# A change to a kernel

A Trainium2 kernel in raw Bass. Each change is traced through the code before it is run; then its result is given, and at the end why.

## The inputs

From the reference program:

~~~python
D_MODEL = 1024
BATCH = 1
SEQ = 2048
DEPTH = 1
DEC_BATCH = 1
DEC_SEQ = 32
PAST_LEN = 1024
CHUNK = 64
PLE_DIM = 256
EPS = 1e-6
N_BRANCH = 3
A_HEAD_DIM = 64
A_HEADS = D_MODEL // 128
A_KV_HEADS = 2
A_WIDTH = A_HEADS * A_HEAD_DIM
A_KV_WIDTH = A_KV_HEADS * A_HEAD_DIM
IDX_HEADS = 4
IDX_DIM = 64
IDX_W_SCALE = (IDX_HEADS * IDX_DIM) ** -0.5
TOPK_MAX = 256
Q_BLOCK = 128
B_WIDTH = D_MODEL // 2
B_GROUPS = 4
B_CHUNK = 128
C_WIDTH = D_MODEL // 2
C_CONV = 31
SPLIT_WIDTHS = (A_WIDTH, A_KV_WIDTH, A_KV_WIDTH, IDX_HEADS * IDX_DIM, IDX_DIM, IDX_HEADS, A_WIDTH,
                2 * B_WIDTH, B_WIDTH, 2 * C_WIDTH, C_WIDTH, N_BRANCH * D_MODEL)
IN_COLS = sum(SPLIT_WIDTHS)
kernel_name = "hybrid_dsa_gmlp_conformer_stream_step"
_drawn_inputs = setup_inputs
def setup_inputs(seed: int = 0) -> dict:
    key = jax.random.key(seed)
    ks = jax.random.split(key, 32)
    f32 = jnp.float32
    def nrm(k, shape, scale):
        return jax.random.normal(k, shape, f32) * scale
    return {
        'x_prompt': nrm(ks[0], (BATCH, SEQ, D_MODEL), 1.0),
        'x_sample': nrm(ks[1], (DEC_BATCH, DEC_SEQ, D_MODEL), 1.0),
        'cache_k': nrm(ks[2], (DEPTH, DEC_BATCH, PAST_LEN, A_KV_HEADS, A_HEAD_DIM), 1.0),
        'cache_v': nrm(ks[3], (DEPTH, DEC_BATCH, PAST_LEN, A_KV_HEADS, A_HEAD_DIM), 1.0),
        'cache_idx_k': nrm(ks[4], (DEPTH, DEC_BATCH, PAST_LEN, IDX_DIM), 1.0),
        'state_conv': nrm(ks[5], (DEPTH, DEC_BATCH, C_CONV - 1, C_WIDTH), 0.5),
        'p_prompt': nrm(ks[6], (DEPTH, BATCH, SEQ, PLE_DIM), 1.0),
        'p_sample': nrm(ks[7], (DEPTH, DEC_BATCH, DEC_SEQ, PLE_DIM), 1.0),
        'norm_g': 1.0 + nrm(ks[8], (DEPTH, D_MODEL), 0.05),
        'w_in': nrm(ks[9], (DEPTH, D_MODEL, IN_COLS), D_MODEL ** -0.5),
        'gmlp_ln_g': 1.0 + nrm(ks[10], (DEPTH, B_WIDTH), 0.05),
        'gmlp_ln_b': nrm(ks[11], (DEPTH, B_WIDTH), 0.02),
        'gmlp_ws': nrm(ks[12], (DEPTH, B_GROUPS, B_CHUNK, B_CHUNK), B_CHUNK ** -0.5),
        'gmlp_bs': 1.0 + nrm(ks[13], (DEPTH, B_GROUPS, B_CHUNK), 0.05),
        'conv_w': nrm(ks[14], (DEPTH, C_CONV, C_WIDTH), C_CONV ** -0.5),
        'conv_b': nrm(ks[15], (DEPTH, C_WIDTH), 0.02),
        'conv_ln_g': 1.0 + nrm(ks[16], (DEPTH, C_WIDTH), 0.05),
        'conv_ln_b': nrm(ks[17], (DEPTH, C_WIDTH), 0.02),
        'w_branch_a': nrm(ks[18], (DEPTH, A_WIDTH, D_MODEL), A_WIDTH ** -0.5),
        'w_branch_b': nrm(ks[19], (DEPTH, B_WIDTH, D_MODEL), B_WIDTH ** -0.5),
        'w_branch_c': nrm(ks[20], (DEPTH, C_WIDTH, D_MODEL), C_WIDTH ** -0.5),
        'w_out': nrm(ks[21], (DEPTH, D_MODEL, D_MODEL), D_MODEL ** -0.5),
        'ple_norm_g': 1.0 + nrm(ks[22], (DEPTH, D_MODEL), 0.05),
        'w_ple_gate': nrm(ks[23], (DEPTH, D_MODEL, D_MODEL), D_MODEL ** -0.5),
        'w_ple': nrm(ks[24], (DEPTH, PLE_DIM, D_MODEL), PLE_DIM ** -0.5),
        'final_norm_g': 1.0 + nrm(ks[25], (D_MODEL,), 0.05),
    }
def setup_inputs(seed=0):
    import zlib
    import numpy as np
    out = dict(_drawn_inputs(seed))
    spreads = {}
    factors = {'gmlp_ln_b': 2.758,
     'gmlp_bs': 6.35,
     'conv_b': 8.0,
     'conv_ln_g': 5.398,
     'conv_ln_b': 26.67,
     'ple_norm_g': 23.915,
     'cache_k': 3.47}
    for name, (base, spread) in spreads.items():
        noise = np.random.default_rng([zlib.crc32(name.encode()), seed]).standard_normal(out[name].shape)
        drawn = base * np.exp(spread * noise) if base else spread * noise
        out[name] = __import__('jax').numpy.asarray(drawn.astype(out[name].dtype))
    for name, factor in factors.items():
        out[name] = (out[name] * factor).astype(out[name].dtype)
    return out
~~~

## The kernel

This version passes the check below. Parts that the changes do not touch are left out, as marked.

~~~python
from contextlib import ExitStack
import numpy as np
import concourse.bass as bass
import concourse.mybir as mybir
from concourse.alu_op_type import AluOpType as ALU
F32 = mybir.dt.float32
F32R = mybir.dt.float32r
BF16 = mybir.dt.bfloat16
I32 = mybir.dt.int32
I16 = mybir.dt.int16
U16 = mybir.dt.uint16
U8 = mybir.dt.uint8
ACT = mybir.ActivationFunctionType
AX = mybir.AxisListType
P = 128
D = 1024
KD = D // P
SEQ, DEC, PAST = 2048, 32, 1024
TILES = SEQ // P + 1
DT = TILES - 1
TOK = SEQ + DEC
SPAN = 416
EPS = 1e-6
HD = 64
HEADS, KVH, IH = 8, 2, 4
# ... lines 26 to 34 left out
SPANS = [(a, SPAN) for a in range(0, TOK, SPAN)]
# ... lines 36 to 42 left out
class Steps:
    def __init__(self, eng, sem):
        self.eng, self.sem, self.base, self.n = eng, sem, 0, 0
    def did(self, ins):
        ins.then_inc(self.sem, 1)
        self.n += 1
    def wait(self):
        self.eng.wait_ge(self.sem, self.base + self.n)
# ... lines 51 to 54 left out
    vec = steps.eng
# ... lines 56 to 66 left out
class Sbuf:
    def __init__(self, nc, at):
        self.nc, self.at = nc, at
    def __call__(self, name, shape, dt=F32):
        size = {F32: 4, F32R: 4, I32: 4, BF16: 2, I16: 2, U16: 2, U8: 1}[dt]
        n = int(np.prod(shape[1:])) * size
        n = (n + 31) // 32 * 32
        t = self.nc.alloc_sbuf_tensor_at(name, shape, dt, offset=self.at)
        self.at += n
        assert self.at <= self.nc.sbuf_usable_end, (name, self.at)
        return t
def f32(ap):
    return ap.bitcast(F32)
def at(t, n=P):
# ... lines 81 to 85 left out
def doubled(eng, dst, src, sem):
    eng.dma_start(dst[0:HD], src).then_inc(sem, 16)
    eng.dma_start(dst[HD:P], src).then_inc(sem, 16)
def stage_constants(c):
    pos, chunk = c.pos, c.chunk
    made, step = c.sem("c_made"), c.sem("c_step")
# ... lines 92 to 101 left out
LEFT = CONV - 1
# ... lines 103 to 105 left out
CW_SPAN = CONVS // 5
# ... lines 107 to 118 left out
HELD = [(0, 2), (2, 5)]
# ... lines 120 to 145 left out
    before = sum(len(scores_in(i, x)) for i in range(FIRST_SCORE[0], j + 1) for x in range(len(SPANS)) if (i, x) < (j, b))
# ... lines 147 to 159 left out
    at = (j - CONV_FROM) * len(SPANS) + b
# ... lines 161 to 163 left out
    at = int(u * UNIT_SPANS)
    return job_us(CONV_FROM + at // len(SPANS), at % len(SPANS))
MASKED = 1e30
PIECE = 512
# ... lines 168 to 180 left out
        self.fills, self.make, self.add = fills, make, add
def stage_select(c):
    nc, sb = c.nc, Sbuf(c.nc, c.after_convolve)
# ... lines 184 to 196 left out
    S = c.sem
# ... lines 198 to 208 left out
    def sync(sp):
# ... lines 210 to 219 left out
        def units(until):
# ... lines 221 to 270 left out
    def vector(vec):
# ... lines 272 to 279 left out
        def prepare(t):
            n = keys_of(t)
            lo = n - PIECE
# ... lines 283 to 295 left out
        def finish(t, threshold, off):
# ... lines 297 to 313 left out
            vec.scalar_tensor_tensor(out=K[:, n - PIECE:n], in0=iota[:], scalar=q_tail[:, edge(t):edge(t) + 1], in1=K[:, n - PIECE:n],
                                     op0=ALU.subtract, op1=ALU.max).then_inc(done[slot[t]], 1)
# ... lines 316 to 359 left out
def stage_gmlp(c):
    nc, sb = c.nc, Sbuf(c.nc, c.after_convolve)
    RING = 4
# ... lines 363 to 378 left out
    S = c.sem
# ... lines 380 to 391 left out
    def sync(sp, rest_of_units):
        c.wait_for_stored(sp, GATED_UNIT_STORED - 1)
        c.wait_for_selected(sp)
        sp.dma_start(w_raw[:], c.I["gmlp_ws"].rearrange("(g i) j -> i g j", g=4)).then_inc(const_full, 16)
        sp.dma_start(bias[:].rearrange("q g i -> q (g i)"),
                     c.I["gmlp_bs"].rearrange("g i -> (g i)").partition_broadcast(P)).then_inc(const_full, 16)
        sp.dma_start(ln_g[:], c.I["gmlp_ln_g"].partition_broadcast(P)).then_inc(const_full, 16)
        sp.dma_start(ln_b[:], c.I["gmlp_ln_b"].partition_broadcast(P)).then_inc(const_full, 16)
# ... lines 400 to 522 left out
        do(vec.scalar_tensor_tensor(out=tmp[:], in0=tmp[:], scalar=0.25, in1=tmp[:], op0=ALU.mult, op1=ALU.mult))
        do(vec.scalar_tensor_tensor(out=var[:], in0=var[:], scalar=1.0 / BW, in1=tmp[:], op0=ALU.mult, op1=ALU.add))
# ... lines 525 to 551 left out
def stage_swish(c):
    nc, sb = c.nc, Sbuf(c.nc, c.after_project)
    X = len(CONV_SPANS)
# ... lines 555 to 557 left out
    sb = Sbuf(nc, c.after_convolve)
# ... lines 559 to 564 left out
    sb = Sbuf(nc, c.after_keys)
    rstd, tmp = (sb(f"w_{n}", [P, CW_SPAN]) for n in ("rstd", "tmp"))
    YS = len(y)
    S = c.sem
# ... lines 569 to 577 left out
    LAST = (X - 1) * CW_SPAN
# ... lines 579 to 583 left out
    def load_gate(sp, x):
# ... lines 585 to 589 left out
        else:
            sp.dma_start(z[:, :, 0:PROMPT_LAST], gates[:, :, LAST:SEQ]).then_inc(z_full, 16)
            sp.dma_start(z[:, :, DEC_LAST:], gates[:, :, SEQ:TOK]).then_inc(z_full, 16)
    def store(sp, x):
# ... lines 594 to 597 left out
        else:
            sp.dma_start(dst[:, :, LAST:SEQ], src[:, :, 0:PROMPT_LAST]).then_inc(y_stored[x % YS], 16)
            sp.dma_start(dst[:, :, SEQ:TOK], src[:, :, DEC_LAST:]).then_inc(y_stored[x % YS], 16)
# ... lines 601 to 621 left out
    def total(pe, bank, values, sem):
        for s in range(4):
            last = pe.matmul(c.psum[:, bank, 0:CW_SPAN], ones[:], values[:, s, :], start=(s == 0), stop=(s == 3))
        last.then_inc(sem, 1)
# ... lines 626 to 653 left out
    def vector(vec):
# ... lines 655 to 658 left out
        def centre(x):
            vec.wait_ge(summed, x + 1)
            mean = c.psum[:, SUM, 0:CW_SPAN].unsqueeze(1).to_broadcast([P, 4, CW_SPAN])
            vec.tensor_tensor(y[x % YS][:], y[x % YS][:], mean, ALU.subtract).then_inc(centred, 1)
# ... lines 663 to 683 left out
        for n, bank in enumerate((5, 7)):
            vec.wait_ge(tail_turned, n + 1)
            vec.tensor_copy(tails[:, :, 2 * n * P:2 * (n + 1) * P].rearrange("q u (s n) -> q s u n", s=2),
                            c.psum[0:LEFT, bank, :].rearrange("q (s u n) -> q s u n", s=2, u=2)).then_inc(tail_copied, 1)
# ... lines 688 to 706 left out
def attend_loads(c):
    NV, HALF = PAST // P + 1, DT // 2
    row = lambda h: Sbuf(c.nc, max(c.after_project, c.scores_at + h * SEQ * 4 + 512 * 4))
# ... lines 710 to 712 left out
    sb = Sbuf(c.nc, c.keys_at)
# ... lines 714 to 720 left out
    def values(sp):
        for g in range(KVH):
            for u in range(2):
                sp.dma_start(c.cache[g][:, :, u, :],
                             c.I["cache_k"].rearrange("(t q g) d -> q t g d", q=P, g=KVH)[:, :, g, :]).then_inc(c.cache_full, 16)
# ... lines 726 to 729 left out
        sp.dma_start(c.vsraw[:, 0:NV - 1, :], c.I["cache_v"].rearrange("(t q g) d -> q t (g d)", q=P, g=KVH)).then_inc(c.vs_full, 16)
        sp.dma_start(c.vsraw[0:DEC, NV - 1, :], c.O["v_sample"].rearrange("(q g) d -> q (g d)", g=KVH)).then_inc(c.vs_full, 16)
    return Operands(keys, values)
def stage_convolve(c):
    nc, sb = c.nc, Sbuf(c.nc, c.after_project)
# ... lines 735 to 737 left out
    zeros, ones = sb("v_zeros", [P, LEFT]), sb("v_ones", [P, LEFT])
# ... lines 739 to 743 left out
    RING = 5
    product = [sb(f"v_product{r}", [P, CW_SPAN]) for r in range(RING)]
# ... lines 746 to 750 left out
    S = c.sem
# ... lines 752 to 759 left out
    def load(sp, u):
# ... lines 761 to 769 left out
        first = x * CW_SPAN - LEFT
# ... lines 771 to 800 left out
    def make(act, u, k):
# ... lines 802 to 814 left out
        if k == 0:
            act.activation(product[n % RING][:], x, ACT.Identity, scale=taps[:, 0:1], bias=taps[:, CONV:CONV + 1]).then_inc(made, 1)
        else:
            act.activation(product[n % RING][:], x, ACT.Identity, scale=taps[:, k:k + 1]).then_inc(made, 1)
    def add(pool, u, k):
# ... lines 820 to 826 left out
        if k in (1, 3):
# ... lines 828 to 830 left out
            pool.tensor_tensor(y[k // 2][:], product[(n - 1) % RING][:], product[n % RING][:], ALU.add).then_inc(added, 1)
        elif k >= 4:
            pool.wait_ge(made, n + 1)
            pool.wait_ge(added, u * ADDED + k - 3)
            pool.tensor_tensor(y[k % 2][:], y[k % 2][:], product[n % RING][:], ALU.add).then_inc(added, 1)
# ... lines 836 to 840 left out
    def load_parameters(sp):
        c.wait_for_early(sp)
        for row, name, n in ((0, "conv_w", CONV), (CONV, "conv_b", 1), (CONV + 1, "conv_ln_g", 1), (CONV + 2, "conv_ln_b", 1)):
            sp.dma_start(par[row:row + n, :], c.I[name]).then_inc(par_full, 16)
        sp.dma_start(state[:], c.I["state_conv"]).then_inc(par_full, 16)
# ... lines 846 to 856 left out
    def fills(pool):
        c.wait_for_early(pool)
        pool.memset(zeros[:], 0.0).then_inc(fills_made, 1)
# ... lines 860 to 863 left out
def stage_trunk(c):
    nc = c.nc
    sb = Sbuf(nc, c.after_hT)
    w_raw = sb("j_w", [P, KD, P])
    w_hi = [sb(f"j_whi{p}", [P, KD, P], F32R) for p in range(2)]
    w_lo = [sb(f"j_wlo{p}", [P, KD, P], F32R) for p in range(2)]
# ... lines 870 to 878 left out
    NS, NAT = PAST + DEC, HD + IH
# ... lines 880 to 884 left out
    S = c.sem
# ... lines 886 to 916 left out
    iqs_ready, product, relu_done, added = (S("i_" + n) for n in ("iqs_ready", "product", "relu_done", "added"))
# ... lines 918 to 924 left out
    IW_GROUPS = [(range(0, 7), 7), (range(7, 14), 5), (range(14, TILES), 6)]
# ... lines 926 to 939 left out
    c.wait_for_early = lambda eng: (eng.wait_ge(product, IH * len(parts(NS))), eng.wait_ge(nat_stored, 32))
# ... lines 941 to 944 left out
    def sync(sp):
        for t in range(TILES):
            if t >= XS:
                sp.wait_ge(normed, t - XS + 1)
            if t == DT:
                sp.dma_start(x_in[t % XS][0:DEC, :], c.I["x_sample"]).then_inc(x_full[t % XS], 16)
            else:
                sp.dma_start(x_in[t % XS][:], c.I["x_prompt"][at(t), :]).then_inc(x_full[t % XS], 16)
            if t == 3:
                sp.dma_start(g_rows[:], c.I["norm_g"].partition_broadcast(P)).then_inc(g_full, 16)
# ... lines 955 to 957 left out
        for u in range(2):
            sp.dma_start(cache[:, :, u, :], c.I["cache_idx_k"].rearrange("(t q) d -> q t d", q=P)).then_inc(cache_full, 16)
# ... lines 960 to 987 left out
        units = select.sync(sp)
# ... lines 989 to 993 left out
    def gpsimd(pool):
        zeros = c.zero[:].unsqueeze(1).to_broadcast([P, KD, P])
        def low(j):
            pool.wait_ge(w_hi_done, j + 1)
            pool.tensor_tensor(w_lo[j % 2][:], w_raw[:], f32(w_hi[j % 2][:]), ALU.subtract).then_inc(w_lo_done, 1)
        for j in range(2):
            pool.wait_ge(w_full, j * 16 + 16)
            pool.tensor_tensor(w_hi[j][:], w_raw[:], zeros, ALU.add).then_inc(w_hi_done, 1)
# ... lines 1002 to 1015 left out
    def scalar(act):
# ... lines 1017 to 1024 left out
        def high(j):
            act.wait_ge(w_full, 16 * j + 16)
            act.wait_ge(bank_full, finished(j - 2))
            act.copy(w_hi[j % 2][:], w_raw[:]).then_inc(w_hi_done, 1)
        def evacuate(j, b):
# ... lines 1030 to 1043 left out
            elif b in (1, 4):
                first, end = HELD[0 if b == 1 else 1]
# ... lines 1046 to 1048 left out
        def relu(n):
# ... lines 1050 to 1052 left out
            act.wait_ge(product, n + 1)
# ... lines 1054 to 1056 left out
        def natural_load(i):
            if i == 0:
                wait_for_stored(act, KV_STORED - 1)
                act.wait_ge(product, len(SCORE_UNITS))
# ... lines 1061 to 1125 left out
    def tensor(pe):
# ... lines 1127 to 1134 left out
        def score(n):
            i, t, x, a, w, h = SCORE_UNITS[n]
            hi, lo = (iks_hi, iks_lo) if t == DT else (ik_hi, ik_lo)
# ... lines 1138 to 1145 left out
            pe.matmul(c.psum[:, 5 + n % 3, 0:w], iqs[i % 2][:, h, :], lo[:, a:a + w], start=False, stop=True).then_inc(product, 1)
        def span(j, b):
# ... lines 1148 to 1161 left out
            bank, p = c.psum[:, bank_of(j, b), 0:SPAN], j % 2
# ... lines 1163 to 1178 left out
        def turn_index_keys(group):
            tiles, bank = IW_GROUPS[group]
# ... lines 1181 to 1214 left out
    def vector(vec):
        steps = Steps(vec, norm_steps)
        def root(tiles):
            cols = slice(tiles.start, tiles.stop)
            vec.wait_ge(squared, tiles.stop)
            steps.did_wait(vec.tensor_scalar(var[:, cols], ssq[:, cols], 1.0 / D, EPS, ALU.mult, ALU.add))
# ... lines 1221 to 1247 left out
        for dst, src in ((slice(0, PAST), cacheT), (slice(PAST, NS), new_ik[:])):
            steps.did_wait(vec.tensor_copy(iks_hi[:, dst], src))
            steps.did_wait(vec.tensor_tensor(iks_lo[:, dst], src, f32(iks_hi[:, dst]), ALU.subtract))
# ... lines 1251 to 1254 left out
        vec.tensor_tensor(ik_lo[:], f32(ik_lo[:]), f32(ik_hi[:]), ALU.subtract).then_inc(ik_ready, 1)
        for g, (tiles, bank) in enumerate(IW_GROUPS):
# ... lines 1257 to 1266 left out
        def split(i):
# ... lines 1268 to 1270 left out
            vec.tensor_tensor(iqs[p][HD:P], iq2[p][HD:P], f32(iqs[p][HD:P]), ALU.subtract).then_inc(iqs_ready, 1)
# ... lines 1272 to 1302 left out
def stage_attend(c):
    nc, sb = c.nc, Sbuf(c.nc, c.first)
    NS, NV = PAST + DEC, PAST // P + 1
    merge_buffers(c)
    QK, PT, PO = 2, (2, 3, 4, 7), (5, 6)
    RING = len(PT)
    k_hi, k_lo, ks_hi, ks_lo = ([sb(f"a_{n}{g}", [P, w], F32R) for g in range(KVH)]
                                for n, w in (("khi", SEQ), ("klo", SEQ), ("kshi", NS), ("kslo", NS)))
    v_p = sb("a_vp", [P, DT, KVH, P], F32R)
    v_s = sb("a_vs", [P, NV, KVH, P], F32R)
    nd = [sb(f"a_nd{p}", [P, SEQ]) for p in range(2)]
    kraw, vraw, vsraw, cache, new_k = c.kraw, c.vraw, c.vsraw, c.cache, c.new_k
    assert sb.at <= c.scores_at
    scores = Sbuf(nc, c.scores_at)
    L = [scores(f"a_l{h}", [P, SEQ]) for h in range(HEADS)]
    second = Sbuf(nc, c.m_o0_at)
    q2 = [b(f"a_q2{p}", [P, HEADS, P]) for p, b in enumerate((sb, second))]
    qs = [b(f"a_qs{p}", [P, HEADS, P], F32R) for p, b in enumerate((sb, second))]
    scale = sb("a_scale", [P, HEADS])
    pT_hi = [sb(f"a_pthi{u}", [P, 512], F32R) for u in range(RING)]
    pT_lo = [sb(f"a_ptlo{u}", [P, 512], F32R) for u in range(RING)]
    za = [sb(f"a_za{p}", [HD, HEADS, P]) for p in range(2)]
    oa = [sb(f"a_oa{p}", [HD, HEADS, P]) for p in range(2)]
    o_low = sb("a_olow", [HD, 512])
    factor = [sb(f"a_factor{g}", [HD, 512]) for g in range(KVH)]
    lows = sb("a_lows", [P, HEADS, 4])
# ... lines 1329 to 1335 stand in the diff
    cache_turned, hi_made = S("a_cache_turned"), S("a_hi_made")
    operands, late_steps, late_ready = S("a_operands"), S("a_late_steps"), S("a_late_ready")
    scale_set = S("a_scale_set")
    nd_full, q_full, za_full, q_scaled, q_hi, q_ready, o_done, stored = (
        [S(f"a_{n}{p}") for p in range(2)] for n in ("nd_full", "q_full", "za_full", "q_scaled", "q_hi", "q_ready", "o_done", "stored"))
    qk_full = S("a_qk_full")
    qk_read = [S(f"a_qk_read{b}") for b in range(QK)]
    po_read = [S(f"a_po_read{g}") for g in range(KVH)]
# ... lines 1344 to 1348 left out
    class Group:
        def __init__(self, n):
            self.n, self.t, self.g = n, n // KVH, n % KVH
            self.m, self.p, self.keys = self.t // 2, self.t % 2, keys_of(self.t)
            self.heads = range(4 * self.g, 4 * self.g + 4)
    groups = [Group(n) for n in range(TILES * KVH)]
    units = ring = keys = 0
    in_slot, weighed_in_slot = [0] * RING, [0] * RING
    for group in groups:
        group.units = []
        for h in group.heads:
            for s, (a, w) in enumerate(parts(group.keys)):
                group.units.append((h, s, a, w, units % QK, units // QK, units))
                units += 1
        group.tiles = []
# ... lines 1364 to 1368 left out
        group.shares = (u, in_slot[u], ring)
        in_slot[u], ring = in_slot[u] + 1, ring + 1
    last_prompt = groups[KVH * DT - 1]
    FREE, AHEAD = 3, 4
    for group in groups:
        group.due, group.exponentials = [[] for _ in group.tiles], [[] for _ in group.tiles]
    for group in groups[1:]:
# ... lines 1376 to 1386 left out
    def in_order(e):
        for unit in groups[0].units:
# ... lines 1389 to 1391 left out
        for group in groups:
# ... lines 1393 to 1407 left out
    def sync(sp):
        def load(t):
# ... lines 1410 to 1413 left out
            if m:
                sp.wait_ge(exp_done, HEADS * (t - 1))
            sp.dma_start(nd[p][:, 0:keys], c.ND_dram[t, :, 0:keys]).then_inc(nd_full[p], 16)
            if m:
                sp.wait_ge(factor_made, KVH * (t - 1))
            sp.dma_start(za[p][:, :, 0:real(t)], by_head(S_ZA)[:, :, at(t)]).then_inc(za_full[p], 16)
        def store(t):
            m, p = t // 2, t % 2
            sp.wait_ge(o_done[p], m * KVH + KVH)
            sp.dma_start(c.B_dram[0].rearrange("s q t -> (s q) t").rearrange("(h d) t -> d h t", d=HD)[:, :, at(t)],
                         oa[p][:, :, 0:real(t)]).then_inc(stored[p], 16)
        for t in range(TILES):
            load(t)
# ... lines 1427 to 1435 stand in the diff
            for k in range(4):
                sp.dma_start(c.m_rows[4 * (x - 1) + k][:], c.m_weight(x, k)).then_inc(c.m_row_full[x], 16)
        store(TILES - 1)
    def gpsimd(pool):
        for h in range(HEADS):
            pool.memset(scale[:, h:h + 1], -(HD ** -0.5) * 2.0 ** (h + 1)).then_inc(scale_set, 1)
        pool.wait_ge(scale_set, HEADS)
        scales = scale[:].unsqueeze(2).to_broadcast([P, HEADS, P])
        zeros = c.zero[:].unsqueeze(1).to_broadcast([P, HEADS, P])
        def split(t):
            m, p = t // 2, t % 2
            pool.wait_ge(q_full[p], m * 32 + 32)
            if t >= 2:
                pool.wait_ge(exp_done, HEADS * (t - 1))
            pool.tensor_tensor(q2[p][:], q2[p][:], scales, ALU.mult).then_inc(q_scaled[p], 1)
            pool.wait_ge(q_scaled[p], m + 1)
            pool.tensor_tensor(qs[p][:], q2[p][:], zeros, ALU.add).then_inc(q_hi[p], 1)
            pool.wait_ge(q_hi[p], m + 1)
            pool.tensor_tensor(qs[p][HD:P], q2[p][HD:P], f32(qs[p][HD:P]), ALU.subtract).then_inc(q_ready[p], 1)
# ... lines 1455 to 1463 left out
        def end(group):
# ... lines 1465 to 1467 left out
            pool.wait_ge(o_done[group.p], group.m * KVH + group.g + 1)
        def late_split(n):
            hi, lo, src, rows = late_splits[n]
            pool.wait_ge(k_full, 128)
            pool.wait_ge(vs_full, 32)
            zero = c.zero[0:rows]
            if len(src.shape) == 3:
                zero = zero.unsqueeze(2)
            pool.tensor_tensor(hi, src, zero.to_broadcast(list(src.shape)), ALU.add).then_inc(late_steps, 1)
            pool.wait_ge(late_steps, n + 1)
            pool.tensor_tensor(lo, src, f32(hi), ALU.subtract).then_inc(late_ready, 1)
            pool.wait_ge(late_ready, n + 1)
        def merge_weights(ks):
# ... lines 1481 to 1489 stand in the diff
        for group in groups:
            if group.n == 4:
                for n in range(len(late_splits)):
                    late_split(n)
            if group.g == 1 and group.t + 2 < TILES:
# ... lines 1495 to 1507 stand in the diff
    cacheT = [c.psum[:, 2 * g:2 * g + 2, :].rearrange("q b n -> q (b n)") for g in range(KVH)]
    splits = [(ks_hi[g][:, 0:PAST], ks_lo[g][:, 0:PAST], cacheT[g], (cache_turned, 1)) for g in range(KVH)]
    splits += [(k_hi[g][:], k_lo[g][:], kraw[g][:], (k_full, 128)) for g in range(KVH)]
    for g in range(KVH):
# ... lines 1512 to 1514 left out
    FIRST_KEYS, FIRST_VALUES = KVH + 1, 2 * KVH + 2
    late_splits = [(ks_hi[g][:, PAST:], ks_lo[g][:, PAST:], new_k[g][:], P) for g in range(KVH)]
    for g in range(KVH):
        for rows, tiles in ((P, slice(0, NV - 1)), (DEC, slice(NV - 1, NV))):
            dst = v_s[0:rows, tiles, g, :]
            late_splits.append((dst[:, :, 0:HD], dst[:, :, HD:P], vsraw[0:rows, tiles, g * HD:(g + 1) * HD], rows))
    def tensor(pe):
        pe.wait_ge(cache_full, 64)
        for g in range(KVH):
# ... lines 1524 to 1526 left out
        def turn(group, x):
            kt, w, u, nu, nk, n, _ = group.tiles[x]
            if x == 0:
                pe.wait_ge(exp_done, HEADS * group.t + 4 * group.g + 4)
            if nu:
                pe.wait_ge(pt_free[u], nu)
            for r, h in enumerate(group.heads):
                last = pe.transpose(c.psum[0:w, PT[u], r * P:(r + 1) * P], L[h][:, kt * P:kt * P + w], c.ident[:])
            last.then_inc(pt_full, 1)
        def share(group):
# ... lines 1537 to 1539 left out
            for r, h in enumerate(group.heads):
# ... lines 1541 to 1549 left out
        def unit(group, unit):
            h, s, a, w, b, nb, n = unit
            hi, lo = (ks_hi[group.g], ks_lo[group.g]) if group.t == DT else (k_hi[group.g], k_lo[group.g])
# ... lines 1553 to 1558 left out
            if nb:
                pe.wait_ge(qk_read[b], nb)
            pe.matmul(c.psum[:, b, 0:w], qs[group.p][:, h, :], hi[:, a:a + w], start=True, stop=False)
            pe.matmul(c.psum[:, b, 0:w], qs[group.p][:, h, :], lo[:, a:a + w], start=False, stop=True).then_inc(qk_full, 1)
# ... lines 1563 to 1580 left out
    def scalar(act):
        for hi, _, src, (sem, n) in splits:
            act.wait_ge(sem, n)
            act.copy(hi, src).then_inc(hi_made, 1)
        def head(group, h):
            n = group.keys
            for b, nb in {unit[4]: unit[5] for unit in group.units if unit[0] == h}.items():
                act.wait_ge(qk_read[b], nb + 1)
# ... lines 1589 to 1597 left out
        def shared(group):
            u, nu, n = group.shares
            act.wait_ge(pt_full, n + 1)
            if group.t:
                act.wait_ge(o_done[1 - group.p], KVH * ((group.t + 1) // 2) - (KVH - 1 - group.g))
# ... lines 1603 to 1610 left out
    def vector(vec):
        steps = Steps(vec, own_steps)
        do = steps.did_wait
        def split(n):
            hi, lo, src, _ = splits[n]
            vec.wait_ge(hi_made, n + 1)
            vec.tensor_tensor(lo, src, f32(hi), ALU.subtract).then_inc(operands, 1)
        for n in range(FIRST_KEYS):
            split(n)
        def unit(group, unit):
# ... lines 1621 to 1625 left out
            if s:
                _, _, _, _, previous, uses, _ = group.units[(h - 4 * group.g) * len(parts(group.keys)) + s - 1]
                vec.wait_ge(qk_read[previous], uses + 1)
            vec.wait_ge(qk_full, n + 1)
            vec.sem_inc(mark, 1)
            vec.tensor_tensor_reduce(out=L[h][:, a:a + w], in0=c.psum[:, b, 0:w], in1=nd[group.p][:, a:a + w],
                                     scale=2.0 ** -(h + 1), scalar=lows[:, h, s - 1:s] if s else HIGHEST, op0=ALU.add, op1=ALU.min,
                                     accum_out=lows[:, h, s:s + 1]).then_inc(qk_read[b], 1)
        def start(group):
# ... lines 1635 to 1637 left out
            vec.wait_ge(exp_done, HEADS * group.t + 4 * group.g + 4)
            if group.t:
                u, nu, n = groups[group.n - KVH].shares
                vec.wait_ge(pt_full, n + 1)
            vec.reciprocal(rs[:, 4 * group.g:4 * group.g + 4], sums[:, 4 * group.g:4 * group.g + 4]).then_inc(rs_ready, 1)
        def low(group, x):
# ... lines 1644 to 1647 left out
            vec.tensor_tensor(pT_lo[u][0:w, :], c.psum[0:w, PT[u], :], f32(pT_hi[u][0:w, :]), ALU.subtract
# ... lines 1649 to 1660 left out
    def wait_for_bank(eng, n):
        if n < QK:
            eng.wait_ge(qk_read[n], len(range(n, units, QK)))
# ... lines 1664 to 1670 left out
MERGED = [(span, b) for span in range(len(SPANS)) for b in (1, 2, 0)]
def merge_buffers(c):
    nc, sb = c.nc, Sbuf(c.nc, c.first)
    c.m_weights = [(sb(f"m_whi{x}", [P, 4, D], F32R), sb(f"m_wlo{x}", [P, 4, D], F32R)) for x in range(3)]
    c.m_after_weights = sb.at
    o = Sbuf(nc, c.scores_at - 3 * 4 * SPAN * 4)
    c.m_o0_at = o.at
    c.m_o_hi, c.m_o_lo = [o("m_ohi0", [P, 4, SPAN], F32R)], [o("m_olo0", [P, 4, SPAN], F32R)]
    c.m_o_raw = [o("m_oraw0", [P, 4, SPAN])]
    assert o.at <= c.scores_at
    rows = Sbuf(nc, c.scores_at)
    c.m_rows = [rows(f"m_row{r}", [P, D]) for r in range(KD)]
    c.m_after_rows = rows.at
    c.m_row_full = [c.sem(f"m_row_full{x}") for x in range(3)]
    c.m_first_hi, c.m_first_lo = c.sem("m_first_hi"), c.sem("m_first_lo")
    c.m_o_full = [c.sem(f"m_o_full{u}") for u in range(2)]
    c.m_o_hi_done, c.m_o_lo_done = c.sem("m_o_hi_done"), c.sem("m_o_lo_done")
    c.m_weight = lambda x, k: c.I["w_branch_" + "abc"[MERGED[x][1]]][k * P:(k + 1) * P, :]
    c.m_o_rows = lambda s: c.B_dram[MERGED[s][1], :, :, MERGED[s][0] * SPAN:(MERGED[s][0] + 1) * SPAN].rearrange("s q t -> q s t")
def split_input(c, pool, s):
    u, zeros = s % 2, c.zero[:].unsqueeze(1).to_broadcast([P, 4, SPAN])
    pool.wait_ge(c.m_o_full[u], 16 * (s // 2 + 1))
    pool.tensor_tensor(c.m_o_hi[u][:], c.m_o_raw[u][:], zeros, ALU.add).then_inc(c.m_o_hi_done, 1)
    pool.wait_ge(c.m_o_hi_done, s + 1)
    pool.tensor_tensor(c.m_o_lo[u][:], c.m_o_raw[u][:], f32(c.m_o_hi[u][:]), ALU.subtract).then_inc(c.m_o_lo_done, 1)
def stage_merge(c):
    nc = c.nc
    sb = Sbuf(nc, c.m_after_weights)
# ... lines 1699 to 1707 left out
    sb = Sbuf(nc, c.m_after_rows)
# ... lines 1709 to 1712 left out
    S = c.sem
    STEPS, LAST = len(MERGED), len(MERGED) - 1
    g_full = [S(f"m_g_full{x}") for x in range(4)]
    product, gated, added, stored = S("m_product"), S("m_gated"), S("m_added"), S("m_stored")
    hi_done, lo_done = S("m_w_hi"), S("m_w_lo")
    c.w_out_full, c.w_out_hi, c.w_out_lo = [S(f"m_w_out_full{k}") for k in range(KD)], S("m_w_out_hi"), S("m_w_out_lo")
    cols = lambda s: slice(MERGED[s][0] * SPAN, (MERGED[s][0] + 1) * SPAN)
# ... lines 1720 to 1722 left out
    def sync(sp):
        attended(sp)
        for s, (span, b) in enumerate(MERGED):
# ... lines 1726 to 1734 left out
    def gpsimd(pool):
        attended(pool)
        for s in range(1, STEPS):
            if s >= 2:
                pool.wait_ge(product, 8 * (s - 1))
            split_input(c, pool, s)
    def tensor(pe):
        for s in range(STEPS):
            x, u = s % 3, s % 2
            if s == 0:
                pe.wait_ge(c.m_first_lo, 4)
# ... lines 1746 to 1748 left out
            w_hi, w_lo = weights[x]
            for n in range(8):
# ... lines 1751 to 1754 left out
                for k in range(4):
                    for q, (wt, o) in enumerate(((w_hi, o_hi), (w_hi, o_lo), (w_lo, o_hi))):
                        last = pe.matmul(c.psum[:, n, 0:SPAN], wt[:, k, n * P:(n + 1) * P], o[u][:, k, :],
                                         start=(k == 0 and q == 0), stop=(k == 3 and q == 2))
                last.then_inc(product, 1)
    def scalar(act):
        attended(act)
        act.wait_ge(c.m_first_lo, 4)
        for x in (1, 2):
            act.wait_ge(c.m_row_full[x], 64)
            for k in range(4):
                act.copy(weights[x][0][:, k, :], rows[4 * (x - 1) + k][:]).then_inc(hi_done, 1)
        for k in range(KD):
            act.wait_ge(lo_done, k + 1)
            act.dma_start(rows[k][:], c.I["w_out"][k * P:(k + 1) * P, :]).then_inc(c.w_out_full[k], 16)
        for span in range(len(SPANS)):
            if span == len(SPANS) - 1:
                c.split_w_out(act, product)
            act.wait_ge(added, 16 * (span + 1))
            act.dma_start(c.M_dram[:, :, span * SPAN:(span + 1) * SPAN].rearrange("s q t -> q s t"), merged[:]).then_inc(stored, 16)
    def vector(vec):
        for x in (1, 2):
            for k in range(4):
                vec.wait_ge(hi_done, 4 * (x - 1) + k + 1)
                vec.tensor_tensor(weights[x][1][:, k, :], rows[4 * (x - 1) + k][:], f32(weights[x][0][:, k, :]), ALU.subtract
                                  ).then_inc(lo_done, 1)
# ... lines 1781 to 1786 stand in the diff
                dst = merged[:, n, :] if x == 0 else tmp[n % 2][:, :]
                if x == 0:
                    vec.wait_ge(stored, 16 * span)
                else:
                    vec.wait_ge(added, 16 * span + 8 * (x - 1) + n)
                vec.tensor_tensor(dst, c.psum[:, n, 0:SPAN], gate[n // 2][:, n % 2, :], ALU.mult).then_inc(gated, 1)
# ... lines 1793 to 1800 stand in the diff
    return Programs(sync=sync, scalar=scalar, vector=vector, tensor=tensor, gpsimd=gpsimd)
def stage_finish(c):
    nc = c.nc
    KP = 2
    rows = c.m_rows
    wide = lambda at, name, dt=F32R: Sbuf(nc, at)(name, [P, KD, D], dt)
    wo_hi, wo_lo, wg_hi = wide(c.first, "f_wohi"), wide(c.first + KD * D * 4, "f_wolo"), wide(c.first + 2 * KD * D * 4, "f_wghi")
    sb = Sbuf(nc, c.m_o1_at)
    wg_lo = [sb(f"f_wglo{k}", [P, D], F32R) for k in range(4)]
# ... lines 1810 to 1812 left out
    sb = Sbuf(nc, c.m_merged_at)
    wp_hi, wp_lo = (sb(f"f_{n}", [P, KP, D], F32R) for n in ("wphi", "wplo"))
    assert sb.at <= c.m_after_tmp
    ple_g = Sbuf(nc, c.m_after_tmp)("f_pleg", [P, D])
    assert c.m_after_tmp + 4 * D <= c.m_o0_at
    sb = Sbuf(nc, c.m_o0_at)
    wg_lo += [sb(f"f_wglo{k}", [P, D], F32R) for k in range(4, KD)]
    assert sb.at <= c.scores_at
    sb = Sbuf(nc, c.m_gates_at)
    h_hi = sb("f_hhi", [P, KD, P], F32R)
    h_lo = sb("f_hlo", [P, KD, P], F32R)
    xn = sb("f_xn", [P, D])
    p_hi = sb("f_phi", [P, KP, P], F32R)
    assert sb.at <= c.m_after_gates
    sb = Sbuf(nc, c.m_after_gates)
    m_raw = sb("f_mraw", [P, KD, P])
    m_hi = sb("f_mhi", [P, KD, P], F32R)
    m_lo = sb("f_mlo", [P, KD, P], F32R)
    x = [sb("f_x0", [P, D]), None]
# ... lines 1832 to 1835 left out
    sb = Sbuf(nc, c.scores_at + 3 * D * 4)
    y = [sb(f"f_y{p}", [P, D]) for p in range(2)]
    fin_g = sb("f_fing", [P, D])
    x[1] = sb("f_x1", [P, D])
    sig = sb("f_sig", [P, D])
    assert sb.at <= c.m_after_rows
    S = c.sem
# ... lines 1843 to 1845 left out
    m_full, m_hi_done, m_lo_done = S("f_m_full"), S("f_m_hi"), S("f_m_lo")
    x_full = [S(f"f_x_full{p}") for p in range(2)]
    p_full = [S(f"f_p_full{p}") for p in range(2)]
    out_product, added, squared, normed, x_turned, h_hi_done, h_lo_done, p_turned = (
        S("f_" + n) for n in ("out_product", "added", "squared", "normed", "x_turned", "h_hi", "h_lo", "p_turned"))
# ... lines 1851 to 1855 left out
    b_out, b_turn, b_gate, b_ple = 0, 2, 4, 6
    xT = pair(b_turn).rearrange("q (k n) -> q k n", k=KD)
    pT = pair(b_turn)[:, 0:KP * P].rearrange("q (k n) -> q k n", k=KP)
    WEIGHTS = [(c.I["w_ple_gate"][k * P:(k + 1) * P, :], wg_hi[:, k, :], wg_lo[k][:], rows[k % RAWS]) for k in range(KD)]
    WEIGHTS += [(c.I["w_ple"][k * P:(k + 1) * P, :], wp_hi[:, k, :], wp_lo[:, k, :], rows[KD % RAWS + k]) for k in range(KP)]
    def split_w_out(act, product):
        act.wait_ge(product, 8 * (len(MERGED) - 3) + 8)
        for k in range(KD):
            act.wait_ge(c.w_out_full[k], 16)
            act.copy(wo_hi[:, k, :], rows[k][:]).then_inc(c.w_out_hi, 1)
        for n in range(RAWS):
            act.wait_ge(c.w_out_lo, n + 1)
            act.dma_start(WEIGHTS[n][3][:], WEIGHTS[n][0]).then_inc(w_full[n], 16)
    def low_of_w_out(vec, k, product):
        vec.wait_ge(c.w_out_hi, k + 1)
# ... lines 1871 to 1876 stand in the diff
    def low(vec, n):
        vec.wait_ge(w_hi_done, n + 1)
        vec.tensor_tensor(WEIGHTS[n][2], WEIGHTS[n][3][:], f32(WEIGHTS[n][1]), ALU.subtract).then_inc(w_lo_done, 1)
    def early(sp):
        sp.dma_start(ple_g[:], c.I["ple_norm_g"].partition_broadcast(P)).then_inc(pleg_full, 16)
        c.merged_stored(sp, 0)
        load(sp, 0)
    def load(sp, t):
# ... lines 1885 to 1887 left out
        if t:
            sp.wait_ge(m_lo_done, t)
        sp.dma_start(m_raw[:, :, 0:r], c.M_dram[:, :, at(t)].rearrange("s q t -> q s t")).then_inc(m_full, 16)
        if t == 1:
            sp.wait_ge(c.w_out_lo, KD)
# ... lines 1893 to 1895 left out
        sp.dma_start(x[p][0:r, :], c.I["x_" + n][rows_of, :]).then_inc(x_full[p], 16)
        sp.dma_start(pl[p][0:r, :], c.I["p_" + n][rows_of, :]).then_inc(p_full[p], 16)
    def sync(sp):
        early(sp)
        load(sp, 1)
        c.merged_stored(sp)
# ... lines 1902 to 1911 stand in the diff
                                         start=(k == 0 and q == 0), stop=(k == ks - 1 and q == 2))
            return last
        def out(t):
            pe.wait_ge(m_lo_done, t + 1)
# ... lines 1916 to 1924 stand in the diff
            p, m = t % 2, t // 2
            pe.wait_ge(normed, t + 1)
            if t:
                pe.wait_ge(p_lo_done, t)
            else:
                c.merged_gated(pe)
            for k in range(KD):
# ... lines 1932 to 1942 left out
            else:
                pe.wait_ge(w_lo_done, KD)
            three(b_gate, h_hi, h_lo, wg_hi, wg_lo, KD).then_inc(gate_product, 1)
# ... lines 1946 to 1948 left out
            else:
                pe.wait_ge(w_lo_done, len(WEIGHTS))
            three(b_ple, p_hi, p_lo, wp_hi, wp_lo, KP).then_inc(ple_product, 1)
    def gpsimd(pool):
# ... lines 1953 to 1962 stand in the diff
            act.wait_ge(added, t + 1)
            if t >= 2:
                act.wait_ge(summed, t - 1)
            act.activation(sig[:], x[p][:], ACT.Square, accum_out=ssq[:, 0:1]).then_inc(squared, 1)
# ... lines 1967 to 1981 left out
        act.wait_ge(c.w_out_lo, KD)
# ... lines 1983 to 1987 left out
        act.dma_start(fin_g[:], c.I["final_norm_g"].partition_broadcast(P)).then_inc(fing_full, 16)
        for t in range(TILES):
# ... lines 1990 to 1992 left out
            act.copy(h_hi[:], xT).then_inc(h_hi_done, 1)
# ... lines 1994 to 2010 left out
    def vector(vec):
# ... lines 2012 to 2016 left out
        def add(t):
            p = t % 2
            vec.wait_ge(out_product, t + 1)
            vec.wait_ge(x_full[p], (t // 2) * 16 + 16)
            vec.tensor_tensor(x[p][:], x[p][:], pair(b_out), ALU.add).then_inc(added, 1)
# ... lines 2022 to 2047 left out
        for t in range(TILES):
            vec.wait_ge(h_hi_done, t + 1)
            vec.tensor_tensor(h_lo[:], xT, f32(h_hi[:]), ALU.subtract).then_inc(h_lo_done, 1)
# ... lines 2051 to 2055 left out
            vec.tensor_tensor(p_lo[:], pT, f32(p_hi[:]), ALU.subtract).then_inc(p_lo_done, 1)
# ... lines 2057 to 2074 left out
OUTPUTS = [("y_prompt", (1, SEQ, D)), ("y_sample", (1, DEC, D)),
           ("k_prompt", (1, 1, SEQ, KVH, HD)), ("v_prompt", (1, 1, SEQ, KVH, HD)),
           ("ik_prompt", (1, 1, SEQ, HD)), ("conv_prompt", (1, 1, CONV - 1, CW)),
           ("k_sample", (1, 1, DEC, KVH, HD)), ("v_sample", (1, 1, DEC, KVH, HD)),
           ("ik_sample", (1, 1, DEC, HD)), ("conv_sample", (1, 1, CONV - 1, CW)),
           ("gmlp_sample", (1, 1, DEC, BW))]
def build(nc, I, O, stages=None):
    with ExitStack() as ctx:
        c = Shared()
        c.nc, c.I, c.O = nc, I, O
        c.lasting_sem = lambda name: ctx.enter_context(nc.semaphore(name))
        passing, held = ExitStack(), []
        def sem(name):
            held.append(passing.enter_context(nc.semaphore(name)))
            return held[-1]
# ... lines 2090 to 2095 left out
        c.sem, c.release_semaphores = sem, release_semaphores
        c.psum = ctx.enter_context(nc.psum_tensor("psum", [P, 8, 512], F32))
        sb = Sbuf(nc, (nc.sbuf_base + 31) // 32 * 32)
        c.ident = sb("ident", [P, P])
        c.zero = sb("zero", [P, 1])
# ... lines 2101 to 2104 left out
        c.ident_ready = c.lasting_sem("ident_ready")
        c.aw = sb("aw", [P, TILES, IH])
        c.sg = sb("sg", [P, TILES, IH])
        c.qpos = sb("qpos", [P, TILES])
        c.lim = sb("lim", [P, TILES])
# ... lines 2110 to 2120 stand in the diff
        c.B_dram = nc.dram_tensor("B_dram", [3, 4, P, TOK], F32).ap()
        c.SC_dram = nc.dram_tensor("SC_dram", [TILES, P, SEQ], F32).ap()
        c.T_dram = nc.dram_tensor("T_dram", [SLOTS, P, TOK], F32).ap()
        identity_step = c.lasting_sem("identity_step")
        parts = [s(c) for s in (stages or STAGES)]
# ... lines 2126 to 2132 left out
        def _(pool):
            pool.memset(c.zero[:], 0.0).then_inc(identity_step, 1)
# ... lines 2135 to 2158 left out
def kernel(**inputs):
# ... lines 2160 to 2162 left out
    arrays, I, O = {}, {}, {}
    for name, value in inputs.items():
        a = np.ascontiguousarray(value)
        arrays[f"in_{name}"] = a = a.reshape(-1, a.shape[-1])
        I[name] = nc.dram_tensor(f"in_{name}", a.shape, F32, kind="ExternalInput").ap()
    for name, shape in OUTPUTS:
        O[name] = nc.dram_tensor(f"out_{name}", (int(np.prod(shape[:-1])), shape[-1]), F32,
# ... lines 2170 to 2173 left out
~~~

## The check

Each version is built for the chip and then run in the instruction-level simulator with its race detector on. The run must end, and the outputs must be finite and agree with the reference within bounds. A version can fail by a data race, a semaphore race, a deadlock, NaN or inf, wrong values, a read of memory that it has not written, or a refusal by the build. The simulator fills memory that was never written with NaN and refuses most reads of bytes that still belong to an earlier tile. The race detector takes semaphore waits and drains, with what follows from them, as order. Queue order serves between TensorE's matmuls and transposes, except in the row-tile case below; on another engine it does not order a compute instruction's write after an earlier compute instruction's read, whatever the distance. It also counts as data races, when nothing orders them, two engines on one PSUM bank and 32-partition quadrant, reads included; two matmuls from different row tiles of one tiling mode into one bank and quadrant; and two Pool instructions in which different Q7 cores both read or both write the same 16 partitions, the cores being counted from each operand's start partition. A wait on an engine's compute instruction covers its earlier compute instructions. Most reads of SBUF or PSUM bytes last written under another tensor's name are refused, padding included.

## Change 1, to the kernel above

~~~diff
--- before.py
+++ after.py
@@ -1329,7 +1329,8 @@
     sums = sb("a_sums", [P, HEADS])
     rs = sb("a_rs", [P, HEADS])
     assert sb.at <= c.m_o0_at
-    first_rows = Sbuf(nc, c.first + 2 * KVH * (SEQ + NS) * 4)("m_firstrows", [P, 4, D])
+    first_rows = [Sbuf(nc, where)(f"m_firstrows{x}", [P, 2, D]) for x, where in enumerate((
+        c.first + 2 * KVH * (SEQ + NS) * 4 + (DT + NV) * KVH * P * 4 + SEQ * 4, c.first + 2 * KVH * (SEQ + NS) * 4))]
     S = c.sem
     own_steps = S("a_steps")
     k_full, v_full, cache_full, vs_full = c.k_full, c.v_full, c.cache_full, c.vs_full
@@ -1427,9 +1428,12 @@
             if t >= 2:
                 store(t - 2)
         sp.dma_start(c.m_o_raw[0][:], c.m_o_rows(0)).then_inc(c.m_o_full[0], 16)
+        weight = c.I["w_branch_" + "abc"[MERGED[0][1]]].rearrange("(k q) n -> q k n", q=P)
+        sp.wait_ge(qk_read[last_prompt.units[-1][4]], last_prompt.units[-1][5] + 1)
+        sp.dma_start(first_rows[0][:], weight[:, 0:2]).then_inc(c.m_row_full[0], 16)
         _, _, u, _, nk, _, _ = last_prompt.tiles[-1]
         sp.wait_ge(pv_used[u], nk + 1)
-        sp.dma_start(first_rows[:], c.I["w_branch_" + "abc"[MERGED[0][1]]].rearrange("(k q) n -> q k n", q=P)).then_inc(c.m_row_full[0], 16)
+        sp.dma_start(first_rows[1][:], weight[:, 2:4]).then_inc(c.m_row_full[0], 16)
         store(TILES - 2)
         sp.wait_ge(pt_full, groups[KVH * DT].tiles[-1][5] + 1)
         for x in (1, 2):
@@ -1481,9 +1485,11 @@
             hi, lo = c.m_weights[0]
             zero = c.zero[:].to_broadcast([P, D])
             for k in ks:
-                pool.tensor_tensor(hi[:, k, :], first_rows[:, k, :], zero, ALU.add).then_inc(c.m_first_hi, 1)
+                row = first_rows[k // 2][:, k % 2, :]
+                pool.wait_ge(c.m_row_full[0], 16 * (k // 2 + 1))
+                pool.tensor_tensor(hi[:, k, :], row, zero, ALU.add).then_inc(c.m_first_hi, 1)
                 pool.wait_ge(c.m_first_hi, k + 1)
-                pool.tensor_tensor(lo[:, k, :], first_rows[:, k, :], f32(hi[:, k, :]), ALU.subtract).then_inc(c.m_first_lo, 1)
+                pool.tensor_tensor(lo[:, k, :], row, f32(hi[:, k, :]), ALU.subtract).then_inc(c.m_first_lo, 1)
                 pool.wait_ge(c.m_first_lo, k + 1)
         split(0)
         split(1)
@@ -1495,13 +1501,12 @@
                 split(group.t + 2)
             if group.n:
                 end(groups[group.n - 1])
-            if group.n == KVH * DT:
+            if group is last_prompt:
                 pool.wait_ge(qk_full, last_prompt.units[-1][6] + 1)
                 split_input(c, pool, 0)
                 pool.wait_ge(c.m_o_lo_done, 1)
-                pool.wait_ge(c.m_row_full[0], 16)
                 merge_weights(range(2))
-            if group.n == KVH * DT + 1:
+            if group.n == KVH * DT:
                 merge_weights(range(2, 4))
             gate(group)
         end(groups[-1])
@@ -1781,6 +1786,8 @@
         for s, (span, b) in enumerate(MERGED):
             x = s % 3
             for n in range(8):
+                if s == LAST:
+                    c.low_of_w_out(vec, n, product)
                 vec.wait_ge(product, 8 * s + n + 1)
                 if n % 2 == 0:
                     vec.wait_ge(g_full[n // 2], 16 * (s + 1))
@@ -1793,8 +1800,6 @@
                 if x:
                     vec.wait_ge(gated, 8 * s + n + 1)
                     vec.tensor_tensor(merged[:, n, :], merged[:, n, :], dst, ALU.add).then_inc(added, 1)
-                if s == LAST:
-                    c.low_of_w_out(vec, n, product)
     c.merged_stored = lambda eng, span=len(SPANS) - 1: eng.wait_ge(stored, 16 * (span + 1))
     c.merged_products = lambda eng, s=LAST: eng.wait_ge(product, 8 * s + 8)
     c.merged_gated = lambda eng, n=8: eng.wait_ge(gated, 8 * LAST + n)
@@ -1871,6 +1876,8 @@
         vec.wait_ge(product, 8 * (len(MERGED) - 2) + 8)
         vec.tensor_tensor(wo_lo[:, k, :], rows[k][:], f32(wo_hi[:, k, :]), ALU.subtract).then_inc(c.w_out_lo, 1)
     c.split_w_out, c.low_of_w_out = split_w_out, low_of_w_out
+    def halves(t):
+        return (h_hi, h_lo) if t == 1 else (m_hi, m_lo)
     def high(act, n):
         act.wait_ge(w_full[n % RAWS], 16 * (n // RAWS + 1))
         act.copy(WEIGHTS[n][1], WEIGHTS[n][3][:]).then_inc(w_hi_done, 1)
@@ -1902,10 +1909,12 @@
         for t in range(2, TILES):
             load(sp, t)
     def tensor(pe):
-        def three(bank, lhs_hi, lhs_lo, w_hi, w_lo, ks):
+        def three(bank, lhs_hi, lhs_lo, w_hi, w_lo, ks, row_ready=None):
             for half in range(2):
                 cols = slice(half * 512, half * 512 + 512)
                 for k in range(ks):
+                    if row_ready and half == 0:
+                        pe.wait_ge(row_ready, k + 1)
                     for q, (a, w) in enumerate(((lhs_hi, w_hi), (lhs_lo, w_hi), (lhs_hi, w_lo))):
                         rhs = w[k][:, cols] if isinstance(w, list) else w[:, k, cols]
                         last = pe.matmul(pair(bank)[:, cols], a[:, k, :], rhs,
@@ -1916,9 +1925,9 @@
             if t:
                 pe.wait_ge(added, t)
             else:
-                pe.wait_ge(c.w_out_lo, KD)
                 c.merged_gated(pe, 2)
-            three(b_out, m_hi, m_lo, wo_hi, wo_lo, KD).then_inc(out_product, 1)
+            hi, lo = halves(t)
+            three(b_out, hi, lo, wo_hi, wo_lo, KD, None if t else c.w_out_lo).then_inc(out_product, 1)
         out(0)
         out(1)
         for t in range(TILES):
@@ -1953,10 +1962,14 @@
         zeros = c.zero[:].unsqueeze(1).to_broadcast([P, KD, P])
         for t in range(TILES):
             pool.wait_ge(m_full, t * 16 + 16)
-            pool.wait_ge(out_product, t)
-            pool.tensor_tensor(m_hi[:], m_raw[:], zeros, ALU.add).then_inc(m_hi_done, 1)
+            if t == 1:
+                c.merged_gated(pool)
+            else:
+                pool.wait_ge(out_product, t)
+            hi, lo = halves(t)
+            pool.tensor_tensor(hi[:], m_raw[:], zeros, ALU.add).then_inc(m_hi_done, 1)
             pool.wait_ge(m_hi_done, t + 1)
-            pool.tensor_tensor(m_lo[:], m_raw[:], f32(m_hi[:]), ALU.subtract).then_inc(m_lo_done, 1)
+            pool.tensor_tensor(lo[:], m_raw[:], f32(hi[:]), ALU.subtract).then_inc(m_lo_done, 1)
     def scalar(act):
         def square(t):
             p = t % 2
@@ -2110,11 +2123,11 @@
         c.parT = sb("parT", [P, 4, CONV + 3])
         c.tailsT = sb("tailsT", [P, 4, 2, LEFT])
         c.pos, c.chunk = sb("c_pos", [P, TILES], I32), sb("c_chunk", [P, TILES], I32)
-        c.first = sb.at
+        c.first = sb.at = (sb.at + 127) // 128 * 128
         c.hT_hi = sb("hT_hi", [P, KD, TOK], F32R)
         c.hT_lo = sb("hT_lo", [P, KD, TOK], F32R)
         c.after_hT = sb.at
-        c.scores_at = nc.sbuf_usable_end // 32 * 32 - HEADS * SEQ * 4
+        c.scores_at = nc.sbuf_usable_end // 256 * 256 - HEADS * SEQ * 4
         c.Y_dram = nc.dram_tensor("Y_dram", [4, P, CONVS], F32).ap()
         c.ND_dram = nc.dram_tensor("ND_dram", [TILES, P, SEQ], F32).ap()
         c.M_dram = nc.dram_tensor("M_dram", [KD, P, TOK], F32).ap()
~~~

### Trace

**Step 1. The diff, hunk by hunk.**
- `first_rows` becomes two [P, 2, D] tensors at new offsets.
- `sync`: the one row load becomes two, both adding 16 to `c.m_row_full[0]`; a `qk_read` wait precedes the first and `pv_used` the second.
- `merge_weights`: a per-k wait of `16 * (k // 2 + 1)`.
- Pool loop: `split_input` and k = 0, 1 move from group 32 to group 31, and k = 2, 3 from 33 to 32.
- Merge `vector`: `low_of_w_out` moves ahead of the product wait at s = 14.
- Finish: `halves(t)` gives t = 1 the pair `h_hi, h_lo`; PE waits on `w_out_lo` row by row; Pool at t = 1 waits for `gated` instead of `out_product`.
- `c.first` is rounded to 128, `scores_at` to 256.

**Step 2. Where do the new rows lie?** Offsets from `c.first`: the four K lists take 2·2·(2048+1056)·4 = 49664 bytes. `v_p` takes 16384 (to 66048), `v_s` 9216 (to 75264), `nd[0]` 8192 (to 83456), and `nd[1]` runs from 83456 to 91648. `first_rows[0]` is 2·1024·4 = 8192 bytes at 49664+25600+8192 = 83456, exactly `nd[1]`. `first_rows[1]` covers 49664 to 57856, inside `v_p`.

**Step 3. Is `nd[1]` still read when row DMA 0 lands?** Odd tiles use it, and the last is t = 15, groups 30 and 31. SP waits on `qk_read[...]` for the last unit of group 31. That increment sits on the `tensor_tensor_reduce` that reads `nd[group.p]`, and earlier Vector reads are covered. Tile 16 uses `nd[0]`. `first_rows[1]` follows the same `pv_used` wait as before. Both are closed by these waits.

**Step 4. Does the earlier `merge_weights` overwrite live keys?** `hi` of weight 0 is bytes 0 to 16384 (`k_hi`) and `lo` is 16384 to 32768 (`k_lo`). The wait `pool.wait_ge(qk_full, last_prompt.units[-1][6] + 1)` stands ahead of it, so every prompt matmul has finished. `split_input` overwrites `q2[1]` and `qs[1]` (8192 bytes at `m_o0_at`), last read for t = 15, behind the same wait. `m_o_raw` starts 13312 bytes in and misses them.

**Step 5. Can Pool at group 31 stall others for ever?** It needs `qk_full`, `m_o_full` and row DMA 0. SP reaches those after `store(14)`, which needs `end(groups[29])`, run in iteration 30. Query split 16 ran in iteration 29. At group 32 Pool needs row DMA 1, which waits on the last prompt PV. `store(15)` comes after both DMAs. No cycle appears.

**Step 6. What does the wait for 16 mean?** SP issues:
`sp.dma_start(first_rows[0][:], weight[:, 0:2]).then_inc(c.m_row_full[0], 16)`, then `sp.wait_ge(pv_used[u], nk + 1)`, then
`sp.dma_start(first_rows[1][:], weight[:, 2:4]).then_inc(c.m_row_full[0], 16)`.
For k = 0 and 1 Pool waits for 16; for k = 2 and 3, for 32. The value 32 needs both DMAs. The value 16 belongs to DMA 0 only if DMA 1 cannot add before Pool's wait is met.

The Trainium skill's DMA page says that the engines' shares finish independently, and that with two DMAs in flight on one semaphore the later one's early completions can fill the count. It asks for one semaphore per in-flight slot. SP's queue does not order completions.

**Step 7. Does `pv_used` order DMA 1 after DMA 0 or after Pool's wait?** SP never waits on `m_row_full[0]`. `pv_used` comes from PE's last PV step of group 31, which takes `pT_hi`/`pT_lo` from Scalar and Vector, made from `L` and the transposes, plus `v_p`. None of these reads `first_rows`.

A path through Pool would have to start after its wait in iteration 31, that is from `merge_weights(range(2))`, `gate(group 31)` or later. `shared(group)` on Scalar waits on `o_done[1 - group.p]`: for group 31 the value is 2·8 − 0 = 16, supplied by `end(groups[29])` in iteration 30, before the wait. `end(groups[31])` runs in iteration 32 and consumes PV 31. The PV body and `gate` are left out, but a gate of group 31 has nothing to feed into its weights' product. The printed lines give no order.

So DMA 1 can be in flight beside DMA 0, and the wait for 16 can be met by a mixture. The read of `first_rows[0]` then also lacks certain order, but its root is the ambiguous semaphore wait. Elsewhere the author uses one semaphore per load (`c.w_out_full[k]`), full totals (64 for four rows) or a dependency between loads (`m_full` behind `m_lo_done`).

**Step 8. `low_of_w_out` ahead of the product wait.** At s = 14 it waits `w_out_hi >= n+1` and product >= 8·13+8 = 112, which frees weight 1 (32 to 64 KiB, where `wo_lo` lies). Scalar makes all eight `w_out_hi` steps before waiting on `w_out_lo` or the last `added`. PE's s = 14 does not need `w_out_lo`. There is no cycle.

**Step 9. Do the t = 1 halves collide?** `h_hi` and `h_lo` start at `m_gates_at`. Pool waits for gated >= 8·14+8 = 120, so all gate reads are over. `act.copy(h_hi[:], xT)` for t = 0 needs turns issued by PE after `out(1)`, and PE completes in order. At t = 2 Pool waits for `out_product` 2, covering `out(0)`'s reads of `m_hi`. `m_raw` is reloaded behind `m_lo_done`.

**Step 10. PE by rows.** In half 0 row k waits for `w_out_lo` k+1, and `w_out_hi` precedes that. Half 1 runs after all eight. Banks 0 and 1 are free by `merged_gated(pe, 2)`.

**Step 11. Alignment.** Together the roundings cost under 352 bytes. The totals cannot be formed from the printed lines; offsets within the stage stay consistent.

**Step 12. Forecast.** The remaining hunks close on printed waits. The fault met first should be `m_row_full[0] >= 16`, which either row DMA's increments can meet. It does not depend on timing for a detector that tracks order, so a semaphore race is expected. A hidden chain through left-out lines is the main chance of a pass.

Verdict before the run: it fails with a semaphore race (chance of passing: 17 in 100).

### Result

The version failed with a semaphore race.

~~~text
SemaphoreRace: SP (I-1202) increments semaphore 235:m_row_full0 from 16 to 32 and is not ordered after Pool (I-3950)'s wait for it >= 16, which can be met by SP (I-1200) (incremented it to 16) and also by this update: on hardware the wait may pass after either.
~~~

## Trying a fix

Steps 6 and 7 found it: I-1200 is the load of `first_rows[0]`, I-1202 that of `first_rows[1]`, and I-3950 Pool's wait for 16. A repair must order I-1202 after I-1200's increments; a wait on SP does so without another semaphore.

~~~diff
--- before.py
+++ after.py
@@ -1434,4 +1434,5 @@
         _, _, u, _, nk, _, _ = last_prompt.tiles[-1]
         sp.wait_ge(pv_used[u], nk + 1)
+        sp.wait_ge(c.m_row_full[0], 16)
         sp.dma_start(first_rows[1][:], weight[:, 2:4]).then_inc(c.m_row_full[0], 16)
         store(TILES - 2)
~~~

When SP issues the second load, all 16 increments of the first have arrived, so a count of 16 can only mean `first_rows[0]`, and 32 means both. The new wait needs only a load SP has already issued, so it adds no cycle, and no total changes. The remaining risk is a second fault, hidden so far, in the finish stage's reused halves or the moved Pool work; the trace's checks of those make it the smaller chance. Chance of passing: 86 in 100.

The patched version passed the check.

The run confirms the cause and the wait on SP, though not on a chip. It cures the fault: the second load's increments now follow the 16 that Pool counts. It gives up the overlap of the two row loads, and SP's later work waits too. "A repair must order" is too strong: two semaphores would need no such order, and an order of the second load after Pool's wait for 16 would also remove the race. The change's other hunks passed together; none was tested alone.

## Why change 1 failed

An increment that a wait for at least a count did not count is safe when ordered after that wait or after the increments it counted; here neither held. Before the change one load and one wait for 16 left nothing ambiguous. A chip could be harmed: the Trainium skill's DMA page reports partial engine completions of two loads filling one count, so Pool could split rows that have not landed.

The trace in hindsight. The forecast was right, by the right cause; steps 6 and 7 decided it. Step 6's "only if DMA 1 cannot add before Pool's wait is met" is too strict: it is enough that DMA 1 adds after DMA 0's increments, which is the order that the patched version supplies. Step 7 rested partly on the left-out PV and `gate` bodies; the race report shows that they give no order. Step 4's "every prompt matmul has finished" is too broad: the `qk_full` wait covers the matmuls that read the keys, but the PV matmuls of group 31 come later, which is why `first_rows[1]` needs the `pv_used` wait. Step 12's "close on printed waits" is too strong: the lines just before `act.copy(h_hi[:], xT)`, whose waits step 9 needs, are left out. The other hunks, which steps 2 to 5 and 8 to 10 found sound, and the roundings, whose totals step 11 could not form, stand unchanged in the patched version, which passed.

To carry over. When a wait for at least a count leaves out some increments of its semaphore, as after one DMA load is split into two, check that each increment left out is ordered after that wait or after the increments that it counts; otherwise add one of these orders, wait for the full total or use separate semaphores.
